# A change to a kernel

A Trainium2 kernel in raw Bass. Each change is traced through the code before it is run; then its result is given, and at the end why.

## The inputs

From the reference program:

~~~python
D_MODEL = 1024
BATCH = 1
SEQ = 512
DEPTH = 2
N_MEM = 256
HEAD_DIM = 64
ROPE_DIM = HEAD_DIM // 4
ROPE_THETA = 500000.0
RMS_EPS = 1e-6
N_TOK_HEADS = 12
N_MEM_HEADS = 4
MIX_WIDTH = (N_TOK_HEADS + N_MEM_HEADS) * HEAD_DIM
MEM_Q = N_MEM_HEADS * HEAD_DIM
D_FF = ((8 * D_MODEL // 3 + 255) // 256) * 256
Q_BLOCK = 128
DSA_KV_RANK = 128
DSA_NOPE = HEAD_DIM - ROPE_DIM
IDX_HEADS = 8
IDX_DIM = 64
DSA_TOPK_MAX = 256
DSA_COLS = [N_TOK_HEADS * HEAD_DIM, DSA_KV_RANK, ROPE_DIM,
            IDX_HEADS * IDX_DIM, IDX_DIM, IDX_HEADS, MEM_Q]
NSA_GROUPS = 2
NSA_HPG = N_TOK_HEADS // NSA_GROUPS
CMP_LEN = 32
CMP_STRIDE = 16
CMP_HIDDEN = 128
SLC_LEN = 64
SLC_TOP_MAX = 16
WIN = 512
NSA_Q_BLOCK = 64
FORCE_SCORE = 1e9
NSA_KV = NSA_GROUPS * HEAD_DIM
NSA_COLS = [N_TOK_HEADS * HEAD_DIM, NSA_KV, NSA_KV, NSA_KV, NSA_KV, NSA_KV, NSA_KV,
            N_TOK_HEADS * 3, MEM_Q]
N_A = (DEPTH + 1) // 2
N_B = DEPTH // 2
N_MIXERS = 2
N_GLA_LAYERS = (DEPTH + 1) // 2
def setup_inputs(seed=0):
    out = dict(first_inputs(seed))
    for name, value in second_inputs(seed + 1).items():
        if name != "x":
            out[name + "_2"] = value
    return out
def setup_inputs(seed=0):
    import zlib
    import numpy as np
    out = dict(_drawn_inputs(seed))
    spreads = {}
    factors = {'mem_norm': 8.0,
     'dsa_ckv_norm': 4.453,
     'nsa_cmp_pos_k': 64.0,
     'gla_b_gate_up_2': 8.0,
     'swa_sinks_2': 8.0,
     'ffn_norm': 3.913,
     'nsa_cmp_pos_v': 5.606,
     'nsa_cmp_k_w1': 4.038,
     'nsa_cmp_k_w2': 3.84}
    for name, (base, spread) in spreads.items():
        noise = np.random.default_rng([zlib.crc32(name.encode()), seed]).standard_normal(out[name].shape)
        drawn = base * np.exp(spread * noise) if base else spread * noise
        out[name] = __import__('jax').numpy.asarray(drawn.astype(out[name].dtype))
    for name, factor in factors.items():
        out[name] = (out[name] * factor).astype(out[name].dtype)
    return out
~~~

## The kernel

This version passes the check below. Parts that the changes do not touch are left out, as marked.

~~~python
from contextlib import ExitStack
import numpy as np
import concourse.bass as bass
from concourse import mybir
F32 = mybir.dt.float32
F32R = mybir.dt.float32r
BF16 = mybir.dt.bfloat16
I32 = mybir.dt.int32
ALU = mybir.AluOpType
ACT = mybir.ActivationFunctionType
AX = mybir.AxisListType
P = 128
SEQ, D, N_MEM, DEPTH = 512, 1024, 256, 2
KT = D // P
TT = SEQ // P
HD, ROPE = 64, 16
# ... lines 17 to 113 left out
PER_PAIR = {n: 18 if n.startswith("nsa") else 8 for n, _ in UNITS}
# ... lines 115 to 117 left out
def attention_unit(kind, u):
    if kind.startswith("nsa"):
# ... lines 120 to 122 left out
def compressed(kind, u):
    return kind.startswith("nsa") and u % 9 == 0
def slot_of(kind, u):
    return u % (9 if kind.startswith("nsa") else 8)
def moved_by_vector(kind, u):
    return not kind.startswith(("nsa", "swa")) and u % 4 == 1
def bank_of(kind, u):
    return u % (3 if kind.startswith("nsa") else 4)
def attention_stream(eng, passes, begin, pair_of_heads):
    for n, (kind, pairs, pair) in enumerate(passes):
        per = PER_PAIR[kind]
# ... lines 134 to 139 left out
        def at(u):
            if u < per:
                return kind, pair, u, pairs - 1
            return (follow[0], follow[2], u - per, 0) if follow else None
        pair_of_heads(per, at)
def heads_before(kind, u):
    return 8 * int(kind[3]) + u // TT
def key_tiles(kind, qt, branch):
    if kind.startswith("mem"):
        return list(range(N_MEM // P))
    if kind.startswith("swa"):
        return [qt - 1, qt] if qt else [0]
    return list(range(qt + 1))
def program(nc, A):
    with ExitStack() as ctx:
# ... lines 155 to 187 left out
        rinv = sb("rinv", [P, 9])
# ... lines 189 to 192 left out
        root, inv_root = rinv[:, 0:TT], oscale[:, 0:TT]
# ... lines 194 to 196 left out
        prob, probT = tmp, sq
# ... lines 198 to 248 left out
            o_tok1 = sb("o_tok1", [P, TT, D], where=s)
            with ExitStack() as s2:
                cmp_w1 = [sb(f"cmp_w1{c}", [P, CMP_PAIRS, P], where=s2) for c in "kv"]
                cmp_x = [sb(f"cmp_x{c}", [P, CMP_PAIRS, 2, N_CMP], where=s2) for c in "kv"]
            q_nsa = sb("q_nsa", [P, TOK_HEADS, SEQ], F32R, s)
        with ExitStack() as s:
            gq = sb("gq", [P, 4, SEQ], where=s)
            gk = sb("gk", [P, 4, SEQ], where=s)
            gv = sb("gv", [P, TT, D], where=s)
            gsilu = sb("gsilu", [P, KT, SEQ], where=s)
            gla_mask = sb("gla_mask", [P, P], I32, s)
            k_inv = sb("k_inv", [P, 4, SEQ], where=s)
            decay = sb("decay", [P, 4, N_CHUNK], where=s)
            with ExitStack() as s2:
                glr = sb("glr", [P, SEQ], where=s2)
                w_gate = sb("w_gate", [16, 4 * P], where=s2)
                g_ab = sb("g_ab", [P, SEQ], where=s2)
                g_la = sb("g_la", [P, SEQ], where=s2)
                g_cum = sb("g_cum", [P, SEQ], where=s2)
                g_exp = sb("g_exp", [P, SEQ], where=s2)
                g_inv = sb("g_inv", [P, SEQ], where=s2)
                g_end = sb("g_end", [P, SEQ], where=s2)
                g_reset = sb("g_reset", [P, SEQ], where=s2)
            k_endT = sb("k_endT", [P, 2, TT, P], where=s)
            state = sb("state", [P, 2, N_CHUNK, 2 * P], where=s)
            attT = sb("attT", [P, 2, TT, P], where=s)
            g_o = [gk, k_inv]
        with ExitStack() as s:
            sq_q = sb("sq_q", [P, KT, SEQ], where=s)
            sk = sb("sk", [P, 2, SEQ], where=s)
            sv = sb("sv", [P, TT, P], where=s)
            k_swa = [sb(f"k_swa_{part}", [P, 2, SEQ], F32R, s) for part in ("hi", "lo")]
            q_swa = sb("q_swa", [P, 2 * SWA_PAIRS, SEQ], F32R, s)
            q_stage2 = sb("q_stage2", [P, 2, SEQ], F32R, s)
            rawmax = sb("rawmax", [P, 9], where=s)
            sinkexp = sb("sinkexp", [P, 9], where=s)
            sink_shift = sb("sink_shift", [P, 9], where=s)
            o_tok2 = sb("o_tok2", [P, TT, D], where=s)
        with ExitStack() as s:
            m = sb("m", [P, KT, SEQ], where=s)
            with ExitStack() as s2:
                gained = sb("gained", [P, KT // 2, SEQ], where=s2)
            mact_hi = sb("mact_hi", [P, HALF_FT, SEQ], F32R, s)
# ... lines 292 to 297 stand in the diff
        def state_bank(n):
            return bank[2 + n % 6][:, 0:2 * P]
        consts_in, mem_in, x_in = sem("consts_in"), sem("mem_in"), [sem("x_in0"), sem("x_in1")]
        cmp_in, gla_in = sem("cmp_in"), sem("gla_in")
        raw_loaded = [sem(f"raw_loaded{b}") for b in range(RAW)]
        hi_ready, lo_ready = sem("hi_ready"), sem("lo_ready")
        chunks_used = sem("chunks_used")
        small_done = sem("small_done")
        evacuated = [sem(f"evacuated{b}") for b in range(2)]
        consts_made = sem("consts_made")
        sq_done, sq_added = sem("sq_done"), sem("sq_added")
        h_made, h_rounded = sem("h_made"), sem("h_rounded")
        h_ready = [sem("h_ready_even"), sem("h_ready_odd")]
        diag_ready, root_ready = sem("diag_ready"), sem("root_ready")
        late_sum, late_inverse, swa_biased = sem("late_sum"), sem("late_inverse"), sem("swa_biased")
        act_made, act_rounded, act_ready = sem("act_made"), sem("act_rounded"), sem("act_ready")
        gain_made = sem("gain_made")
        gain_rounded, gain_split = sem("gain_rounded"), [sem("gain_split_even"), sem("gain_split_odd")]
        gained_sq_done, gained_sq_added = sem("gained_sq_done"), sem("gained_sq_added")
        x_normed, m_scaled = sem("x_normed"), sem("m_scaled")
        x_added = [sem("x_added_even"), sem("x_added_odd")]
        ckv_normed, roped = sem("ckv_normed"), sem("roped")
        idx_ready, idx_relu, idx_weighed = sem("idx_ready"), sem("idx_relu"), sem("idx_weighed")
        idx_added, idx_chain = sem("idx_added"), sem("idx_chain")
        dsa_masked = sem("dsa_masked")
        q_staged, pos0_staged = sem("q_staged"), sem("pos0_staged")
        q_rounded, q_split, k_rounded, k_split = sem("q_rounded"), sem("q_split"), sem("k_rounded"), sem("k_split")
        scores_ready, max_ready, probs_ready = sem("scores_ready"), sem("max_ready"), sem("probs_ready")
        transposed, pv_done, o_done = sem("transposed"), sem("pv_done"), sem("o_done")
        probT_ready = [sem("probT_ready0"), sem("probT_ready1")]
        rawmax_ready, sum_ready, rinv_ready = sem("rawmax_ready"), sem("sum_ready"), sem("rinv_ready")
        sink_shifted, sink_ready = sem("sink_shifted"), sem("sink_ready")
        oscale_ready = sem("oscale_ready")
        cat_rounded = sem("cat_rounded")
        cmp_built, gelu_done = sem("cmp_built"), sem("gelu_done")
        g_absed, g_logged, g_cummed, g_exped, g_ended, g_gated = (sem("g_absed"), sem("g_logged"), sem("g_cummed"),
                                                                  sem("g_exped"), sem("g_ended"), sem("g_gated"))
        g_diffed, gds_ready, state_made = sem("g_diffed"), sem("gds_ready"), sem("state_made")
        go_made, go_rounded, go_split = sem("go_made"), sem("go_rounded"), sem("go_split")
        std_ready = sem("std_ready")
        dve_step, act_step = sem("dve_step"), sem("act_step")
        relu_done, stored = sem("relu_done"), sem("stored")
        def col(name, k=0):
# ... lines 341 to 376 left out
        def both_heads(kind, j, tile):
            q = split_queries(kind)[0]
            for hh in range(2):
                rows, others = slice(HD * hh, HD * hh + HD), slice(HD - HD * hh, P - HD * hh)
# ... lines 381 to 404 left out
        def _(pool):
# ... lines 406 to 420 left out
            def stage(hh, kind, pair, u, i):
                rows = slice(HD * hh, HD * hh + HD)
# ... lines 423 to 430 left out
                if kind.startswith("nsa"):
# ... lines 432 to 434 left out
                q, head, _ = split_queries(kind)
                src = q[:, bass.ds(head + hh + 2 * i, 1), :].rearrange("p a n -> p (a n)")
# ... lines 437 to 440 left out
            def add_sink(kind, pair, u, i):
                head, four = heads_before(kind, u), slice(slot_of(kind, u), slot_of(kind, u) + TT)
                pool.wait_ge(sink_ready, head + 1 + 2 * i)
                nc.gpsimd.tensor_tensor(oscale[:, four], psum_p[:, four], sinkexp[:, four], ALU.add).then_inc(sum_ready, 1)
            def pair_of_heads(per, at):
                for hh in range(2):
                    half = range(hh * per // 2, (hh + 1) * per // 2)
                    if at(0)[0].startswith("swa"):
# ... lines 449 to 453 left out
            def add_normed(name):
# ... lines 455 to 458 left out
                for k in range(1, KT, 2):
                    pool.wait_ge(m_scaled, KT * b + k + 1)
                    nc.gpsimd.tensor_tensor(x[:, k, :], x[:, k, :], tmp[:, k % 2, :], ALU.add).then_inc(x_added[1], 1)
# ... lines 462 to 483 left out
            def index_scores(qt):
# ... lines 485 to 491 left out
                for h in range(IDX_HEADS):
# ... lines 493 to 496 left out
                    nc.gpsimd.tensor_tensor(tile, tile, weighed[c % 2][:, 0:n], ALU.add).then_inc(idx_added, 1)
# ... lines 498 to 524 left out
        def _(pe):
# ... lines 526 to 530 left out
            def three(out, w, xs, first, last, swap=False):
                (wh, wl), (xh, xl) = w, xs
                for n, (a, b) in enumerate(((wh, xh), (wh, xl), (wl, xh))):
                    if swap:
                        a, b = b, a
                    r = nc.tensor.matmul(out, a, b, start=first and n == 0, stop=last and n == 2)
# ... lines 537 to 549 left out
            def column_tile(name, hs=(h_hi, h_lo), n=SEQ, last=True, norm=None, cat=None):
# ... lines 551 to 553 left out
                for k in range(0 if norm else KT):
                    if cat == "gla":
                        pe.wait_ge(go_split, k + 1)
                    elif cat:
# ... lines 558 to 635 left out
            def scores(kind, pair, u, i):
                hh, qt, br = attention_unit(kind, u)
                per, o, l = PER_PAIR[kind], HD * hh, int(kind[3]) if kind[3:] else 0
                g = UNIT0[kind] + pair * per + u
                out = score_bank[bank_of(kind, u)]
                if u % (per // 2) == 0:
                    pe.wait_ge(q_staged, STAGED[kind] + 2 * pair + hh + 1 + 2 * i)
                pe.wait_ge(probs_ready, g - kind.startswith("swa") + per * i)
                if compressed(kind, u):
                    nc.tensor.matmul(out[:, 0:P], ident_b[:, :], masks_b[:, 2 * P:3 * P], start=True, stop=False)
                    for a in range(TT):
                        r = nc.tensor.matmul(out[:, 32 * a:32 * a + N_CMP], q_pos0[o:o + HD, a * P:(a + 1) * P],
                                             k_cmp[o:o + HD, l * N_CMP:(l + 1) * N_CMP], start=False, stop=a == TT - 1)
                    r.then_inc(scores_ready, 1)
                    return
                kts = key_tiles(kind, qt, br)
                n = len(kts) * P
                if kind.startswith("mem"):
                    nc.tensor.matmul(out[:, 0:n], q_plain[o:o + HD, qt * P:(qt + 1) * P], k_mem[o:o + HD, l, pair, :],
                                     start=True, stop=True).then_inc(scores_ready, 1)
                    return
                q = staged(kind)[:, hh, qt * P:(qt + 1) * P]
                if kind == "dsa":
                    ks, mask = [k[:, 0:n] for k in k_dsa], dsa_mask[:, qt, 0:n]
                elif kind.startswith("swa"):
                    ks, mask = [k[:, l, kts[0] * P:(qt + 1) * P] for k in k_swa], masks_b[:, 2 * P - n:2 * P]
                else:
                    ks, mask = [k[:, 2 * (br - 1) + l, 0:n] for k in k_nsa], masks_b[:, P:2 * P]
                for part, k in enumerate(ks):
                    nc.tensor.matmul(out[:, 0:n], q, k, start=part == 0, stop=False)
                m0 = n - P if kind.startswith("nsa") else 0
                nc.tensor.matmul(out[:, m0:n], ident_b[:, :], mask, start=False, stop=True).then_inc(scores_ready, 1)
            def transposes(kind, pair, u, i):
                _, qt, br = attention_unit(kind, u)
                per = PER_PAIR[kind]
                g = UNIT0[kind] + pair * per + u
                pe.wait_ge(probs_ready, g + 3 + per * i)
                pe.wait_ge(probT_ready[g % 2], g // 2 + 1 + per // 2 * i)
                for n in range(1 if compressed(kind, u) else len(key_tiles(kind, qt, br))):
                    r = nc.tensor.transpose(probT_bank[g % 2][:, n * P:(n + 1) * P], prob[:, g % 2, n * P:(n + 1) * P], ident[:, :])
                r.then_inc(transposed, 1)
            def values(kind, pair, u, i):
                hh, qt, br = attention_unit(kind, u)
# ... lines 679 to 685 stand in the diff
                    return
                kts = key_tiles(kind, qt, br)
                for n, kt in enumerate(kts):
                    if kind == "dsa":
                        v = dsa_v[:, kt, :]
                    elif kind.startswith("mem"):
                        v = v_mem[:, l, kt, (2 * pair + hh) * HD:(2 * pair + hh + 1) * HD]
                    elif kind.startswith("swa"):
# ... lines 694 to 700 stand in the diff
                    scores(*at(u))
                for u in range(2):
                    transposes(*at(u))
            def pair_of_heads(per, at):
                for u in range(per):
                    if at(u + 4):
                        scores(*at(u + 4))
                    if at(u + 2):
                        transposes(*at(u + 2))
                    values(*at(u))
            def concat(prefix, kind, units):
                o_tok = output_of(kind)
                pe.wait_ge(o_done, 2 + units)
                for j in range(KT):
                    name = f"{prefix}.{j}"
                    bank_free(JOB[name])
                    for a in range(TT):
                        r = nc.tensor.transpose(of(name)[:, a * P:(a + 1) * P], o_tok[:, a, j * P:(j + 1) * P], ident[:, :])
                    r.then_inc(small_done, 1)
            def up(prefix, tiles, norm):
                n0, t0 = JOB[f"{prefix}.0"], CHUNK[f"{prefix}.0"]
                with pe.Fori(0, tiles // 4) as i:
                    for u in range(4):
                        bank_free(n0 + u, 4, i)
                        chunk_ready(t0 + u, 4, i)
                        out = bank[(n0 + u) % 2][:, :]
                        if u == 0:
                            r = after_norm(out, t0 + u, (h_hi, h_lo), norm)
                        else:
                            for k in range(KT):
                                r = three(out, slot(t0 + u, k), (h_hi[:, k, :], h_lo[:, k, :]), k == 0, k == KT - 1)
                        r.then_inc(chunks_used, 1)
            def down(prefix, hi, lo, tiles, per_tile, step, before):
                n0, t0 = JOB[f"{prefix}.0"], CHUNK[f"{prefix}.0"]
                with pe.Fori(0, KT // step) as i:
                    for j in range(step):
                        bank_free(n0 + j, step, i)
                        for c in range(per_tile):
                            t = t0 + j * per_tile + c
                            chunk_ready(t, step * per_tile, i)
                            ks_ = min(KT, tiles - c * KT)
                            for k in range(ks_):
# ... lines 743 to 748 left out
            pe.sem_inc(pv_done, 2)
# ... lines 750 to 912 left out
            for stage, h in GLA_STAGES:
                if stage == "gate":
                    column_tile(f"gg{h}")
                elif stage == "scores":
                    pe.wait_ge(g_gated, 12)
                    gla_scores(h)
                elif stage == "outputs":
                    gla_outputs(h)
                elif stage == "sum":
                    gla_sum(h)
                elif stage == "norm":
# ... lines 924 to 955 left out
        def _(act):
# ... lines 957 to 979 left out
            def deviation(job, n=SEQ, scale=1.0):
                if job == "sum.final":
                    wait_evacuated(act, job)
                    nc.scalar.activation(rinv[:, 0:2 * TT], oscale[:, 0:2 * TT], ACT.Sqrt, bias=eps[:, 0:1]).then_inc(root_ready, 1)
# ... lines 984 to 1021 left out
            def exponentials(kind, pair, u, i):
                _, qt, br = attention_unit(kind, u)
                per = PER_PAIR[kind]
                g, s4 = UNIT0[kind] + pair * per + u, slot_of(kind, u)
                act.wait_ge(max_ready, g + 1 + per * i)
                act.wait_ge(transposed, g + 1 + per * i)
                if compressed(kind, u):
                    nc.scalar.activation(prob[:, g % 2, 0:P], c_shift[:, :, :].rearrange("p a c -> p (a c)"), ACT.Exp).then_inc(probs_ready, 1)
                    return
                n = P * len(key_tiles(kind, qt, br))
                nc.scalar.activation(prob[:, g % 2, 0:n], score_bank[bank_of(kind, u)][:, 0:n], ACT.Exp, bias=nmax[:, s4:s4 + 1],
                                     accum_out=psum_p[:, s4:s4 + 1]).then_inc(probs_ready, 1)
                if kind.startswith("swa") and u % TT == TT - 1:
                    four = slice(s4 - TT + 1, s4 + 1)
                    act.wait_ge(sink_shifted, heads_before(kind, u) + 1 + 2 * i)
                    nc.scalar.activation(sinkexp[:, four], sink_shift[:, four], ACT.Exp).then_inc(sink_ready, 1)
            def move_transposed(kind, pair, u, i):
                _, qt, br = attention_unit(kind, u)
                per = PER_PAIR[kind]
                g, n = UNIT0[kind] + pair * per + u, P if compressed(kind, u) else P * len(key_tiles(kind, qt, br))
                act.wait_ge(transposed, g + 3 + per * i)
                act.wait_ge(pv_done, g + 1 + per * i)
                nc.scalar.activation(probT[:, g % 2, 0:n], probT_bank[g % 2][:, 0:n], ACT.Copy).then_inc(probT_ready[g % 2], 1)
# ... lines 1045 to 1110 left out
            act.sem_inc(probs_ready, 2)
            act.sem_inc(probT_ready[0], 1)
            for part in range(2):
                half = slice(part * KT // 2, (part + 1) * KT // 2)
# ... lines 1115 to 1162 left out
            for l in range(DEPTH):
                if l == 1:
# ... lines 1165 to 1180 left out
                    move("cmp_hv", cmp_hv[:, :, :, 0:N_CMP], hidden.unsqueeze(2).to_broadcast([P, 2, TT, N_CMP]), ACT.Gelu_apprx_tanh)
                    move("cmp_k", k_cmp[:, :], of("cmp_k")[:, 0:2 * N_CMP])
                    product("cmp_v")
                    for a in range(TT):
                        rows = slice(32 * a, 32 * a + 32)
# ... lines 1186 to 1244 left out
            for stage, h in GLA_STAGES:
                if stage == "gate":
                    move(f"gg{h}", gsilu[:, h, :], func=ACT.Silu)
                elif stage == "scores":
                    name = f"gket{h}"
                    move(name, k_endT[:, h % 2, :, :], of(name)[:, :].rearrange("p (a n) -> p a n", a=TT))
                elif stage == "outputs":
# ... lines 1252 to 1258 left out
                elif stage == "sum":
                    deviation(f"gosum{h}", scale=float(KT // 2))
                elif stage == "split":
# ... lines 1262 to 1301 left out
        def _(dve):
# ... lines 1303 to 1309 left out
            def add_square(k, name, n=SEQ, per=0, i=0):
# ... lines 1311 to 1313 left out
                nc.vector.tensor_tensor(sqacc[:, 0:n], sqacc[:, 0:n], sq[:, k % 2, 0:n], ALU.add).then_inc(sq_added, 1)
            def roots_on_diagonal(job, n=SEQ):
                a = n // P
                if job[4:] in ROOTED:
                    wait_product(dve, job)
                    nc.vector.tensor_tensor(inv_root[:, :], of(job)[:, 0:TT], eps_out[:, :], ALU.add).then_inc(evacuated[JOB[job] % 2], 1)
# ... lines 1320 to 1323 left out
            def on_diagonal(by_token, a=TT):
                nc.vector.scalar_tensor_tensor(diag[:, 0:a * P].rearrange("p (a n) -> p a n", a=a), ident[:, :].unsqueeze(1).to_broadcast([P, a, P]),
                                               float(D), by_token[:, 0:a].unsqueeze(2).to_broadcast([P, a, P]), ALU.mult, ALU.mult).then_inc(diag_ready, 1)
            def roots_of_two_norms():
                job = "sum.final"
                wait_product(dve, job)
                step(nc.vector.tensor_scalar(mean_sq[:, :], of(job)[:, 0:TT], EPS, None, ALU.add))
                step(nc.vector.reciprocal(mean_sq[:, :], mean_sq[:, :]))
                nc.vector.tensor_copy(oscale[:, 0:TT], of(job)[:, 0:TT])
                nc.vector.tensor_tensor(oscale[:, TT:2 * TT], of(job)[:, TT:2 * TT], mean_sq[:, :], ALU.mult).then_inc(evacuated[JOB[job] % 2], 1)
                dve.wait_ge(root_ready, ROOTED.index("final") + 1)
                step(nc.vector.reciprocal(oscale[:, 0:2 * TT], rinv[:, 0:2 * TT]))
                step(nc.vector.tensor_tensor(mean_sq[:, :], oscale[:, 0:TT], oscale[:, TT:2 * TT], ALU.mult))
# ... lines 1337 to 1343 left out
            def norm(name, src, hi, lo, rstd, n=SEQ):
                b = NORMS.index(name)
                def whole(k):
                    if k >= 4:
                        dve.wait_ge(h_ready[k % 2], KT // 2 * b + k // 2 - 1)
                    nc.vector.scalar_tensor_tensor(norm_tile(k)[:, 0:n], src[:, k, :], both_gains[:, k:k + 1] if name == "mixpre0" else col(name, k),
                                                   rstd, ALU.mult, ALU.mult).then_inc(h_made, 1)
# ... lines 1351 to 1363 left out
            def rope(name):
# ... lines 1365 to 1368 left out
                nc.vector.tensor_tensor(t[:, 0, :], raw, rope_c[:, :], ALU.mult).then_inc(dve_step, 1)
# ... lines 1370 to 1372 left out
                nc.vector.tensor_tensor(t[:, 1, :], of(job)[:, :], rope_s[:, :], ALU.mult).then_inc(evacuated[JOB[job] % 2], 1)
                dve.wait_ge(dve_step, steps[0])
                wait_evacuated(dve, job)
                nc.vector.tensor_tensor(out, t[:, 0, :], t[:, 1, :], ALU.add).then_inc(roped, 1)
            def index_top(qt):
                n = (qt + 1) * P
                tile = score[:, qt % 2, 0:n]
                if qt:
# ... lines 1381 to 1384 left out
                    nc.vector.tensor_scalar(dsa_mask[:, qt, 0:n], tile, -2e38, NEG, ALU.is_gt, ALU.mult).then_inc(dsa_masked, 1)
                else:
                    nc.vector.tensor_copy(dsa_mask[:, 0, 0:P], masks[:, P:2 * P]).then_inc(dsa_masked, 1)
            def rest_of_queries(kind, j, tile):
                dve.wait_ge(q_rounded, 2 * (split_queries(kind)[2] + j) + 2)
                for part, hi, lo in both_heads(kind, j, tile):
                    nc.vector.tensor_tensor(lo, part, hi.bitcast(F32), ALU.subtract).then_inc(q_split, 1)
            def rest_of_keys(n, raw, hi, lo):
                dve.wait_ge(k_rounded, n + 1)
                nc.vector.tensor_tensor(lo, raw, hi.bitcast(F32), ALU.subtract).then_inc(k_split, 1)
            def maximum(kind, pair, u, i):
                _, qt, br = attention_unit(kind, u)
                per, group = PER_PAIR[kind], int(kind[3]) if kind[3:] else 0
                g, s4 = UNIT0[kind] + pair * per + u, slot_of(kind, u)
                dve.wait_ge(scores_ready, g + 1 + per * i)
                if compressed(kind, u):
                    src = score_bank[bank_of(kind, u)][:, 0:P].rearrange("p (a c) -> p a c", a=TT)
                    r0 = 2 * (6 * group + u // 9)
                    nc.vector.tensor_reduce(c_max[:, :, 0], src, AX.X, ALU.max).then_inc(rawmax_ready, 1)
                    dve.wait_ge(rawmax_ready, r0 + 1 + 4 * i)
                    nc.vector.tensor_scalar(c_max[:, :, 0], c_max[:, :, 0], NEG / 10, None, ALU.max).then_inc(rawmax_ready, 1)
                    dve.wait_ge(rawmax_ready, r0 + 2 + 4 * i)
                    nc.vector.tensor_tensor(c_shift[:, :, :], src, c_max[:, :, :].to_broadcast([P, TT, 32]), ALU.subtract).then_inc(max_ready, 1)
                    return
                src = score_bank[bank_of(kind, u)][:, 0:P * len(key_tiles(kind, qt, br))]
                if kind.startswith("swa"):
                    r0 = 24 + g - UNIT0["swa0"]
                    nc.vector.tensor_reduce(rawmax[:, s4:s4 + 1], src, AX.X, ALU.max, negate=True).then_inc(rawmax_ready, 1)
                    dve.wait_ge(rawmax_ready, r0 + 1 + per * i)
                    head = 8 * group + u // 4 + 2 * i
                    nc.vector.tensor_tensor(nmax[:, s4:s4 + 1], rawmax[:, s4:s4 + 1], nsinks[:, bass.ds(head, 1)], ALU.min).then_inc(max_ready, 1)
                    if u % TT == TT - 1:
                        four = slice(s4 - TT + 1, s4 + 1)
                        dve.wait_ge(max_ready, g + 1 + per * i)
                        nc.vector.tensor_scalar(sink_shift[:, four], nmax[:, four], sinks[:, bass.ds(head, 1)], None, ALU.add).then_inc(sink_shifted, 1)
                else:
                    nc.vector.tensor_reduce(nmax[:, s4:s4 + 1], src, AX.X, ALU.max, negate=True).then_inc(max_ready, 1)
            def move_transposed(kind, pair, u, i):
                _, qt, br = attention_unit(kind, u)
                per = PER_PAIR[kind]
                g, n = UNIT0[kind] + pair * per + u, P if compressed(kind, u) else P * len(key_tiles(kind, qt, br))
                dve.wait_ge(transposed, g + 3 + per * i)
                dve.wait_ge(pv_done, g + 1 + per * i)
                nc.vector.tensor_copy(probT[:, g % 2, 0:n], probT_bank[g % 2][:, 0:n]).then_inc(probT_ready[g % 2], 1)
            def output(kind, pair, u, i):
                hh, qt, br = attention_unit(kind, u)
# ... lines 1431 to 1437 stand in the diff
                else:
                    of_head = bass.ds(((6 if nsa else 8) * group + hh) * HD + P * i, HD)
                gate, gate2 = (bass.ds((6 * group + hh) * 3 + br + 6 * i, n) for n in (1, 2))
                r1 = g if g < UNIT0["nsa0"] else g - (UNIT0["mem1"] - UNIT0["nsa0"])
                if compressed(kind, u):
                    r0 = 6 * group + u // 9
                    dve.wait_ge(pv_done, g + 3 + per * i)
                    nc.vector.tensor_scalar(c_scale[:, :, 0], out[:, TT * HD:TT * HD + TT], 1e-30, None, ALU.max).then_inc(sum_ready, 1)
                    dve.wait_ge(sum_ready, r0 + 1 + 2 * i)
                    r2 = 10 * (3 * group) + 5 * (u // 9)
                    nc.vector.reciprocal(c_scale[:, :, 0], c_scale[:, :, 0]).then_inc(oscale_ready, 1)
                    dve.wait_ge(oscale_ready, 2 * r2 + 1 + 20 * i)
                    nc.vector.tensor_tensor(c_scale[:, :, :], c_scale[:, :, :], gates[:, :, gate], ALU.mult).then_inc(oscale_ready, 1)
                    dve.wait_ge(oscale_ready, 2 * r2 + 2 + 20 * i)
# ... lines 1452 to 1466 stand in the diff
                else:
                    factor = oscale[:, s4:s4 + 1]
                    if br == 1:
                        r2 = 10 * (3 * group) + 5 * (u // 9) + (u % 9 + 1) // 2
                        dve.wait_ge(probs_ready, g + 4 + per * i)
                        nc.vector.reciprocal(rinv[:, s4:s4 + 2], psum_p[:, s4:s4 + 2]).then_inc(oscale_ready, 1)
                        dve.wait_ge(oscale_ready, 2 * r2 + 1 + 20 * i)
                        nc.vector.tensor_tensor(oscale[:, s4:s4 + 2], rinv[:, s4:s4 + 2], gates[:, qt, gate2], ALU.mult).then_inc(oscale_ready, 1)
                        dve.wait_ge(oscale_ready, 2 * r2 + 2 + 20 * i)
                dve.wait_ge(pv_done, g + 3 + per * i)
                if nsa:
                    dve.wait_ge(o_done, g + 2 + per * i)
                    nc.vector.scalar_tensor_tensor(o_tok[:, qt, of_head], out[:, 0:HD], factor, o_tok[:, qt, of_head], ALU.mult, ALU.add).then_inc(o_done, 1)
                else:
                    nc.vector.tensor_scalar(o_tok[:, qt, of_head], out[:, 0:HD], factor, None, ALU.mult).then_inc(o_done, 1)
            def attention_begin(at):
                for u in range(4):
                    maximum(*at(u))
# ... lines 1485 to 1496 stand in the diff
            def concat(prefix, n):
                for j in range(KT):
                    name = f"{prefix}.{j}"
                    dve.wait_ge(cat_rounded, KT * n + j + 1)
                    nc.vector.tensor_tensor(h_lo[:, j, :], of(name)[:, :], h_hi[:, j, :].bitcast(F32), ALU.subtract).then_inc(evacuated[JOB[name] % 2], 1)
            def up_gated(l):
                n0, t0 = JOB[f"up{l}.0"], CHUNK[f"up{l}.0"]
                with dve.Fori(0, FT // 2) as i:
                    for f in range(2):
                        c = FT * l + f
                        b = n0 + 2 * f + 1
                        dve.wait_ge(chunks_used, t0 + 2 * f + 2 + 4 * i)
                        dve.wait_ge(evacuated[(b - 1) % 2], (b - 1) // 2 + 1 + 2 * i)
                        nc.vector.tensor_tensor(tmp[:, f, :], sq[:, f, :], bank[b % 2][:, :], ALU.mult).then_inc(act_made, 1)
                        dve.wait_ge(act_made, c + 1 + 2 * i)
                        dve.sem_inc(evacuated[b % 2], 1)
                        dve.wait_ge(act_rounded, c + 1 + 2 * i)
                        j = bass.ds(2 * i + f, 1)
                        nc.vector.tensor_tensor(act_lo[:, j, :].rearrange("p a n -> p (a n)"), tmp[:, f, :],
                                                act_hi[:, j, :].rearrange("p a n -> p (a n)").bitcast(F32), ALU.subtract).then_inc(act_ready, 1)
            def up_relu(l, half):
                n0, t0 = JOB[f"mup{l}{half}.0"], CHUNK[f"mup{l}{half}.0"]
                c0, r0 = 2 * FT + HALF_FT * (2 * l + half), HALF_FT * (2 * l + half)
                with dve.Fori(0, HALF_FT // 4) as i:
                    for f in range(4):
                        b = n0 + f
                        dve.wait_ge(relu_done, r0 + f + 1 + 4 * i)
                        nc.vector.tensor_tensor(tmp[:, f % 2, :], sq[:, f % 2, :], bank[b % 2][:, :], ALU.mult).then_inc(act_made, 1)
                        dve.wait_ge(act_made, c0 + f + 1 + 4 * i)
                        dve.sem_inc(evacuated[b % 2], 1)
                        dve.wait_ge(act_rounded, c0 + f + 1 + 4 * i)
                        j = bass.ds(4 * i + f, 1)
                        nc.vector.tensor_tensor(mact_lo[:, j, :].rearrange("p a n -> p (a n)"), tmp[:, f % 2, :],
                                                mact_hi[:, j, :].rearrange("p a n -> p (a n)").bitcast(F32), ALU.subtract).then_inc(act_ready, 1)
            def down(prefix, per_tile, step_, name, dst, add):
                n0, t0 = JOB[f"{prefix}.0"], CHUNK[f"{prefix}.0"]
                zero_sum(name)
                if name == "final":
                    nc.vector.memset(spare[:, :], 0.0).then_inc(gained_sq_added, 2)
                with dve.Fori(0, KT // step_) as i:
                    for j in range(step_):
                        b = bank[(n0 + j) % 2][:, :]
                        d = dst[:, bass.ds(step_ * i + j, 1), :].rearrange("p a n -> p (a n)")
                        dve.wait_ge(chunks_used, t0 + (j + 1) * per_tile + step_ * per_tile * i)
                        ins = nc.vector.tensor_tensor(d, d, b, ALU.add) if add else nc.vector.tensor_copy(d, b)
                        ins.then_inc(evacuated[(n0 + j) % 2], 1)
                        add_square(j, name, per=step_, i=i)
                        if name == "final":
                            dve.wait_ge(gained_sq_done, j + 1 + step_ * i)
                            dve.wait_ge(gained_sq_added, j + 2 + step_ * i)
                            nc.vector.tensor_tensor(spare[:, :], spare[:, :], tmp[:, j % 2, :], ALU.add).then_inc(gained_sq_added, 1)
            dve.sem_inc(o_done, 2)
# ... lines 1549 to 1558 left out
            of_final, of_next = (slice(GAINS.index(n) * KT, (GAINS.index(n) + 1) * KT) for n in ("final", "mixpre0"))
            nc.vector.tensor_tensor(both_gains[:, :], cols[:, of_final], cols[:, of_next], ALU.mult)
            nc.vector.tensor_copy(ident_b[:, :], ident[:, :])
            nc.vector.tensor_copy(masks_b[:, :], masks[:, :])
            nc.vector.tensor_scalar(nsinks[:, :], sinks[:, :], -1.0, None, ALU.mult).then_inc(consts_made, 1)
            index_top(0)
            rstd = inverse("ckvsum")
            nc.vector.scalar_tensor_tensor(ckv_n[:, :], ckv[:, :], col("ckv"), rstd, ALU.mult, ALU.mult).then_inc(ckv_normed, 1)
# ... lines 1567 to 1593 left out
            for l in range(DEPTH):
                if l == 1:
# ... lines 1596 to 1602 left out
                    for c, s_ in enumerate("kv"):
                        for g in range(2):
# ... lines 1605 to 1607 left out
                            for half in range(2):
                                rows = slice(HD * half, HD * half + HD)
                                tok = src[rows, half:half + 16 * (N_CMP - 1) + 2 * (CMP_PAIRS - 1) + 1]
                                out = cmp_x[c][rows, :, g, :]
                                pos = cmp_pos[c][rows, :].unsqueeze(2).to_broadcast([HD, CMP_PAIRS, N_CMP])
                                win = bass.AP(tok.tensor, tok.offset, [tok.ap[0], [2, CMP_PAIRS], [16, N_CMP]])
                                ins = nc.vector.tensor_tensor(out, win, pos, ALU.add)
# ... lines 1615 to 1631 left out
                for j in range(KT):
                    name = f"wo{l}.{j}"
                    wait_product(dve, name)
                    nc.vector.tensor_tensor(x[:, j, :], x[:, j, :], of(name)[:, :], ALU.add).then_inc(evacuated[JOB[name] % 2], 1)
# ... lines 1636 to 1646 left out
            for k in range(KT):
                nc.vector.scalar_tensor_tensor(x[:, k, :], x[:, k, :], col("final", k), of("inv.x")[:, :], ALU.mult, ALU.mult).then_inc(x_normed, 1)
# ... lines 1649 to 1652 left out
            for h in range(4):
                name = f"gz{h}"
                dve.wait_ge(g_absed, h + 1)
                nc.vector.tensor_scalar(g_la[:, :], of(name)[:, :], col(f"gla_b{h}"), 0.0, ALU.add, ALU.min).then_inc(evacuated[JOB[name] % 2], 1)
# ... lines 1657 to 1660 left out
                nc.vector.tensor_tensor_scan(g_cum[:, :], g_reset[:, :], g_la[:, :], 0.0, ALU.mult, ALU.add).then_inc(g_cummed, 1)
                dve.wait_ge(g_cummed, 2 * h + 2)
                cum = g_cum[:, :].rearrange("p (n c) -> p n c", c=GLA_CHUNK)
                last = cum[:, :, GLA_CHUNK - 1:GLA_CHUNK].to_broadcast([P, N_CHUNK, GLA_CHUNK])
# ... lines 1665 to 1668 left out
                nc.vector.scalar_tensor_tensor(gq[:, h, :], gq[:, h, :], float(P) ** -0.5, g_exp[:, :], ALU.mult, ALU.mult).then_inc(g_gated, 1)
                nc.vector.tensor_tensor(k_inv[:, h, :], gk[:, h, :], g_inv[:, :], ALU.mult).then_inc(g_gated, 1)
                dve.wait_ge(g_exped, 3 * h + 3)
                nc.vector.tensor_tensor(gk[:, h, :], gk[:, h, :], g_end[:, :], ALU.mult).then_inc(g_gated, 1)
# ... lines 1673 to 1675 left out
            def gla_scores(h):
                name = f"gatt{h}"
                wait_product(dve, name)
                nc.vector.copy_predicated(attT[:, h % 2, :, :], gla_mask[:, :].unsqueeze(1).to_broadcast([P, TT, P]),
                                          of(name)[:, :].rearrange("p (a n) -> p a n", a=TT)).then_inc(evacuated[JOB[name] % 2], 1)
                for n in range(N_CHUNK - 1):
# ... lines 1682 to 1685 left out
                    if n:
                        dve.wait_ge(state_made, (N_CHUNK - 2) * h + n)
                        ins = nc.vector.scalar_tensor_tensor(state[:, h % 2, n + 1, :], state[:, h % 2, n, :], decay[:, h, n:n + 1], state_bank(n),
                                                             ALU.mult, ALU.add)
# ... lines 1690 to 1695 left out
            def gla_norm(h):
                wait_product(dve, f"goinv{h}")
                rstd = of(f"goinv{h}")
                for j in range(2):
                    step(nc.vector.scalar_tensor_tensor(tmp[:, j, :], g_o[j][:, h, :], col(f"gla_n{j}"), rstd[:, :], ALU.mult, ALU.mult))
# ... lines 1701 to 1703 left out
                    nc.vector.tensor_tensor(gsilu[:, 2 * h + j, :], tmp[:, j, :], gsilu[:, 2 * h + j, :], ALU.mult).then_inc(go_made, 1)
# ... lines 1705 to 1709 left out
            for stage, h in GLA_STAGES:
                if stage == "scores":
                    gla_scores(h)
                elif stage == "sum":
                    roots_on_diagonal(f"gosum{h}")
                elif stage == "norm":
                    gla_norm(h)
                elif stage == "split":
                    gla_split(h)
            for l in range(DEPTH):
                if l == 1:
# ... lines 1721 to 1728 left out
                    def projected(name, n, out, bias, *scale):
                        wait_product(dve, name)
                        nc.vector.tensor_tensor(out, of(name)[:, :], spare[:, :], ALU.mult).then_inc(evacuated[JOB[name] % 2], 1)
                        wait_evacuated(dve, name)
                        nc.vector.tensor_scalar(out, out, bias, *(scale or [None]), *([ALU.add] + [ALU.mult] * len(scale))).then_inc(swa_biased, 1)
# ... lines 1734 to 1746 left out
                for j in range(KT):
# ... lines 1748 to 1751 left out
                    else:
                        ins = nc.vector.tensor_scalar(m[:, j, :], of(name)[:, :], col("swa_b_out", j), None, ALU.add)
                    ins.then_inc(evacuated[JOB[name] % 2], 1)
                    add_square(j, f"mixpost{l}")
                def add_normed(name):
# ... lines 1757 to 1759 left out
                    def scaled(k):
                        if b or k >= 2:
                            dve.wait_ge(x_added[k % 2], KT // 2 * b + k // 2)
                        nc.vector.scalar_tensor_tensor(tmp[:, k % 2, :], m[:, k, :], col(name, k), rstd, ALU.mult, ALU.mult).then_inc(m_scaled, 1)
                    def rest_of_gained(k):
                        dve.wait_ge(gain_rounded, KT * GAINED.index(follow) + k + 1)
                        nc.vector.scalar_tensor_tensor(h_lo[:, k, :], x[:, k, :], col(follow, k), h_hi[:, k, :].bitcast(F32),
                                                       ALU.mult, ALU.subtract).then_inc(gain_split[0], 1)
                    scaled(0)
                    for k in range(0, KT, 2):
                        scaled(k + 1)
                        dve.wait_ge(m_scaled, KT * b + k + 1)
                        nc.vector.tensor_tensor(x[:, k, :], x[:, k, :], tmp[:, 0, :], ALU.add).then_inc(x_added[0], 1)
# ... lines 1773 to 1781 left out
                for half in range(2):
                    up_relu(l, half)
                    if half:
                        wait_product(dve, f"sum.mlppre{l}")
                        nc.vector.tensor_scalar(mean_sq[:, :], of(f"sum.mlppre{l}")[:, 0:TT], EPS, None, ALU.add).then_inc(
                            evacuated[JOB[f"sum.mlppre{l}"] % 2], 1)
                        wait_evacuated(dve, f"sum.mlppre{l}")
                        step(nc.vector.scalar_tensor_tensor(eps_out[:, :], mean_sq[:, :], EPS, mean_sq[:, :], ALU.mult, ALU.mult))
# ... lines 1790 to 1808 left out
def weight_stream(v):
# ... lines 1810 to 1828 left out
    for l in range(DEPTH):
# ... lines 1830 to 1835 left out
        for half in range(2):
            f = slice(half * D_FF2 // 2, (half + 1) * D_FF2 // 2)
# ... lines 1838 to 1900 left out
~~~

## The check

Each version is built for the chip and then run in the instruction-level simulator with its race detector on. The run must end, and the outputs must be finite and agree with the reference within bounds. A version can fail by a data race, a semaphore race, a deadlock, NaN or inf, wrong values, a read of memory that it has not written, or a refusal by the build. The simulator fills memory that was never written with NaN and refuses most reads of bytes that still belong to an earlier tile.

## Change 1, to the kernel above

~~~diff
--- before.py
+++ after.py
@@ -292,6 +292,10 @@
             mact_lo = sb("mact_lo", [P, HALF_FT, SEQ], F32R, s)
         bank = [ctx.enter_context(nc.psum_tensor(f"bank{b}", [P, SEQ], F32)) for b in range(8)]
         score_bank, probT_bank, o_bank = bank[2:4] + bank[0:2], bank[4:6], bank[6:8]
+        def output_place(kind, u, g):
+            if kind.startswith("swa"):
+                return o_bank[g // TT % 2][:, HD * (u % TT):HD * (u % TT + 1)]
+            return o_bank[g % 2][:, 0:HD]
         def index_bank(n):
             return bank[2 + n % 6]
         late_sum_bank, late_inverse_bank = bank[6], bank[7]
@@ -679,7 +683,10 @@
                 per, l = PER_PAIR[kind], int(kind[3]) if kind[3:] else 0
                 g = UNIT0[kind] + pair * per + u
                 pe.wait_ge(probT_ready[g % 2], g // 2 + 2 + per // 2 * i)
-                pe.wait_ge(o_done, g + 1 + per * i)
+                if not kind.startswith("swa"):
+                    pe.wait_ge(o_done, g + 1 + per * i)
+                elif u % TT == 0:
+                    pe.wait_ge(o_done, g - 2 + per * i)
                 if compressed(kind, u):
                     r = nc.tensor.matmul(o_bank[g % 2][:, 0:TT * HD + TT], probT[:, g % 2, 0:P], v_cmp[:, l, :], start=True, stop=True)
                     r.then_inc(pv_done, 1)
@@ -694,7 +701,7 @@
                         v = sv[:, kt, l * HD:(l + 1) * HD]
                     else:
                         v = v_nsa[:, kt, (br - 1) * P + l * HD:(br - 1) * P + (l + 1) * HD]
-                    r = nc.tensor.matmul(o_bank[g % 2][:, 0:HD], probT[:, g % 2, n * P:(n + 1) * P], v, start=n == 0, stop=n == len(kts) - 1)
+                    r = nc.tensor.matmul(output_place(kind, u, g), probT[:, g % 2, n * P:(n + 1) * P], v, start=n == 0, stop=n == len(kts) - 1)
                 r.then_inc(pv_done, 1)
             def attention_begin(at):
                 for u in range(4):
@@ -1431,7 +1438,7 @@
                 per, o_tok, group = PER_PAIR[kind], output_of(kind), int(kind[3]) if kind[3:] else 0
                 g, s4 = UNIT0[kind] + pair * per + u, slot_of(kind, u)
                 nsa, swa = kind.startswith("nsa"), kind.startswith("swa")
-                out = o_bank[g % 2]
+                out = o_bank[g // TT % 2] if swa else o_bank[g % 2]
                 if kind.startswith("mem"):
                     c = (TOK_HEADS + 2 * pair + hh) * HD
                     of_head = slice(c, c + HD)
@@ -1452,15 +1459,21 @@
                     nc.vector.tensor_tensor(o_tok[:, :, of_head], out[:, 0:TT * HD].rearrange("p (a n) -> p a n", a=TT),
                                             c_scale[:, :, :].to_broadcast([P, TT, HD]), ALU.mult).then_inc(o_done, 1)
                     return
-                dve.wait_ge(probs_ready, g + 3 + per * i)
                 if swa:
-                    if u % TT == 0:
-                        head, four = heads_before(kind, u), slice(s4, s4 + TT)
+                    four = slice(s4 - TT + 2, s4 + 2) if u % TT == TT - 2 else slice(s4 - TT + 1, s4 + 1)
+                    head = heads_before(kind, u)
+                    if u % TT == TT - 2:
                         dve.wait_ge(sum_ready, 12 + head + 1 + 2 * i)
                         nc.vector.reciprocal(rinv[:, four], oscale[:, four]).then_inc(rinv_ready, 1)
+                    if u % TT == TT - 1:
                         dve.wait_ge(rinv_ready, UNIT0["swa0"] - (UNIT0["mem1"] - UNIT0["nsa0"]) + head + 1 + 2 * i)
-                    factor = rinv[:, s4:s4 + 1]
-                elif not nsa:
+                        dve.wait_ge(pv_done, g + 3 + per * i)
+                        nc.vector.tensor_tensor(o_tok[:, :, of_head], out[:, 0:TT * HD].rearrange("p (a n) -> p a n", a=TT),
+                                                rinv[:, four].rearrange("p (a b) -> p a b", b=1).to_broadcast([P, TT, HD]),
+                                                ALU.mult).then_inc(o_done, TT)
+                    return
+                dve.wait_ge(probs_ready, g + 3 + per * i)
+                if not nsa:
                     nc.vector.reciprocal(rinv[:, s4:s4 + 1], psum_p[:, s4:s4 + 1]).then_inc(rinv_ready, 1)
                     dve.wait_ge(rinv_ready, r1 + 1 + per * i)
                     factor = rinv[:, s4:s4 + 1]
@@ -1485,12 +1498,9 @@
                 if moved_by_vector(at(1)[0], 1):
                     move_transposed(*at(1))
             def pair_of_heads(per, at):
-                swa = at(0)[0].startswith("swa")
                 for u in range(per):
-                    if at(u + 4) and not (swa and u % TT == 1):
+                    if at(u + 4):
                         maximum(*at(u + 4))
-                    if at(u + 5) and swa and u % TT == 0:
-                        maximum(*at(u + 5))
                     if at(u + 2) and moved_by_vector(at(u + 2)[0], at(u + 2)[2]):
                         move_transposed(*at(u + 2))
                     output(*at(u))
~~~

### Trace

1. The hunks.
- Hunk 1: new `output_place`. For swa it returns `o_bank[g // TT % 2]`, columns `HD * (u % TT)` onward, 64 wide. Other kinds are unchanged.
- Hunk 2: PE `values`. For swa the `o_done` wait is kept only at `u % TT == 0`, with value `g - 2 + per * i`.
- Hunk 3: the value matmuls write `output_place(kind, u, g)`.
- Hunk 4: DVE `output` takes `out` from `o_bank[g // TT % 2]` for swa.
- Hunk 5: swa `output`. The reciprocal into `rinv[:, four]` moves to `u % 4 == 2`. One `tensor_tensor` at `u % 4 == 3` writes `o_tok` and adds 4 to `o_done`. The `probs_ready` wait is gone for swa.
- Hunk 6: DVE `pair_of_heads` issues `maximum(u + 4)` on every u.

2. Numbers. TT = 4, HD = 64, per = 8 for swa. G is the running unit, `g + per * i`. Seeds: `o_done` 2, `pv_done` 2, `probs_ready` 2. After value unit G, `pv_done` = G + 3, which matches the passing wait `g + 3`. Is `UNIT0["swa0"]` a multiple of 4? All passes have 8 units per pair except nsa with 18. The code has `r0 = 6 * group + u // 9` with two groups, which gives 12 heads × 9 = 108 units, a multiple of 4. So `g % 4 == u % 4`, and `8 * i` leaves `g // 4 % 2` unchanged. Head hh = 0 uses bank 6 or 7, hh = 1 the other, and PE and DVE use the same expression.

3. Four groups in one bank. Unit u writes columns 64·(u % 4) with `start=n == 0`. The Trainium skill, PSUM — Partial Sum Buffer, states that a first matmul clears the written-bits of the whole bank but leaves the data. Each unit's one or two matmuls (`[qt - 1, qt] if qt else [0]`) are consecutive, so no two groups are open together. The earlier columns keep their sums until the read. 256 fp32 columns fit the 512 of a bank.

4. Bank reuse, PE against DVE. With S = `UNIT0["swa0"]`, `o_done` is S + 2 once all earlier units are out, then S + 6, S + 10 and so on. At G = S + 4m the PE waits for G − 2 = S + 4m − 2, which is S + 2 + 4(m − 1): heads 0 to m − 2 have been read.
- m = 2: wait S + 6, head 0 read, and head 0 used the same bank.
- Last head, m = 15: wait S + 58, head 13 read.
- Each awaited value is one the counter really takes.
- m = 1: wait S + 2, all earlier passes are out.
- m = 0: wait S − 2, looser than the old S + 1. Whether the earlier users of banks 6 and 7 are already ordered depends on lines left out; `scores` waits on `q_staged` first.
- The total is still 8 per pair, so `concat`'s `2 + units` holds.
- The DVE read waits `pv_done` ≥ G + 3 at the head's last unit, when the PE has moved to the other bank.

5. Shapes. At `u % 4 == 2`, s4 = 2 gives `slice(0, 4)` and s4 = 6 gives `slice(4, 8)`. At `u % 4 == 3`, s4 = 3 gives `slice(0, 4)` and s4 = 7 gives `slice(4, 8)`. These match `add_sink`'s slots. The `tensor_tensor` has one PSUM input and one SBUF input, with a free shape of 4 × 64 on all operands, legal on the vector engine. `rinv` is written at u = 2 and read at u = 3 behind `rinv_ready`, still one increment per head.

6. Can DVE deadlock? At u = 2 the DVE has issued `maximum` up to unit 6 and waits `sum_ready` for head 0. That needs `sink_ready`, hence `exponentials(3)`, hence `max_ready` ≥ 4 (issued in `attention_begin`), `transposed` ≥ G + 1 and `sink_shifted`. None of these needs `o_done`. `maximum(6)` needs `scores(6)`, which waits `probs_ready` ≥ G − 1: with seed 2, exponentials of unit G − 4 = 2. The PE reaches it after `values(1)`, whose only `o_done` wait lay at unit S. At u = 3, `maximum(7)` needs `scores(7)`, issued after `values(2)`, and `pv_done` needs `values(3)`. At u = 6, `sum_ready` for head 1 needs `exponentials(7)`, then `transposes(5)`, issued at PE u = 3. The printed waits form no cycle.

7. `nmax` reuse. `maximum(G + 8)` rewrites slot s4 after `scores_ready` ≥ G + 9. `scores(G + 8)` waited for exponentials of G + 4, whose increment follows the read by `exponentials(G)` in ACT's FIFO. The DVE's own read in `sink_shift` is followed by waits on later DVE increments. This is ordered by `scores`' wait.

8. `psum_p` reuse. Pool's `add_sink` for head 0 reads slots 0–3. ACT's `exponentials(S + 8)` rewrites slot 0 through `accum_out`. What orders the two? ACT waits `max_ready` ≥ G + 1, from `maximum(8)`, issued at u = 4. That is after the DVE's `sum_ready` wait at u = 2. For head 1 the wait is at u = 6, and slot 4 is rewritten by unit 12, whose maximum comes at next-pair u = 0. Both chains run through the `sum_ready` wait.

9. `sinkexp` and `sink_shift`. ACT rewrites `sinkexp[0:4]` at unit 11, after `sink_shifted` from `maximum(11)` at u = 7, again behind the u = 2 wait. That same wait proves ACT's read of `sink_shift[0:4]` complete, through `sink_ready`, before the DVE rewrites it at u = 7.

10. `oscale` and `rinv`. Pool rewrites `oscale[0:4]` for head 2 after `sink_ready`, which follows `maximum(11)` at u = 7. The reciprocal that read it completed at the `rinv_ready` wait of u = 3. For head 1 the wait is at u = 7, and `maximum(15)` comes at next-pair u = 3. `rinv[0:4]` is read at u = 3 and rewritten at next-pair u = 2. Between them, at u = 7, stands `pv_done` ≥ G + 3, but `values(4..7)` waited only for the previous head's `o_done`. Both are DVE instructions, and intervening waits on later DVE increments (`rawmax_ready` in `maximum(8)`, `rinv_ready` at u = 7) order them, since that skill page gives the vector queue as strict FIFO.

11. The removed `probs_ready` wait. It guarded the read of `psum_p`, which the swa path on DVE does not read. `pv_done` ≥ G + 3 implies it anyway, through `probT_ready` and `transposed`. Score banks: `scores(G + 4)` waits for `exponentials(G)`, which followed `maximum(G)`. The removed early `maximum(u + 5)` carried no wait of its own beyond those now issued one trip later, and the order of `max_ready` increments is unchanged.

12. Pass boundary. `at(u)` runs into the following pass. From swa0 to swa1, G and `heads_before` (8 + u // 4) run on, and step 4's arithmetic holds unchanged. A following non-swa pass is not visible; the pass list is left out. Such a unit would wait `o_done` ≥ G + 1, reached at the last head's jump.

13. Weighing. The printed lines show no fault. The riskiest new access is the PE's rewrite of a head's bank after the batched read, closed by `pe.wait_ge(o_done, g - 2 + per * i)`. Next is ACT's rewrite of `psum_p`, closed by the `sum_ready` wait at `u % TT == TT - 2`. What remains open is the first swa unit's looser wait and the left-out Pool and ACT orders. The version is expected to pass.

Verdict before the run: it passes the check (chance of passing: 77 in 100).

### Result

The version passed the check.

## Why change 1 passed

A near version failed with a data race:

~~~text
PsumBankConflict: PSUM bank conflict (core 0): DVE READ(bank6) and the earlier PE WRITE(bank6) both use PSUM bank 6, partitions 0-31, and nothing orders them: the earlier instruction is PE instruction #9253 and engine DVE is only synchronized with PE instructions through #9243.
Prior Instruction I-8054 :  PE Matmult out=[dt.float32@bank6_set+64:[[512, 128], [1, 64]]] in=[dt.float32@sv_set+256:[[512, 128], [1, 64]], dt.float32@sq_set+128:[[1024, 128], [1, 128]]] start_tensor_calc=False stop_tensor_calc=True tile_size=(128, 128) tile_position=(0, 0)  update:S[pv_done]++1
[cut]
~~~

From that version to this one (the hunks that bear on the fault; 3 others are left out):

~~~diff
--- before.py
+++ after.py
@@ -293,7 +293,8 @@
         bank = [ctx.enter_context(nc.psum_tensor(f"bank{b}", [P, SEQ], F32)) for b in range(8)]
         score_bank, probT_bank, o_bank = bank[2:4] + bank[0:2], bank[4:6], bank[6:8]
-        def output_place(kind, g):
-            first = HD * (g // 2 % 2) if kind.startswith("swa") else 0
-            return o_bank[g % 2][:, first:first + HD]
+        def output_place(kind, u, g):
+            if kind.startswith("swa"):
+                return o_bank[g // TT % 2][:, HD * (u % TT):HD * (u % TT + 1)]
+            return o_bank[g % 2][:, 0:HD]
         def index_bank(n):
             return bank[2 + n % 6]
@@ -683,5 +684,8 @@
                 g = UNIT0[kind] + pair * per + u
                 pe.wait_ge(probT_ready[g % 2], g // 2 + 2 + per // 2 * i)
-                pe.wait_ge(o_done, g + 1 - 2 * kind.startswith("swa") + per * i)
+                if not kind.startswith("swa"):
+                    pe.wait_ge(o_done, g + 1 + per * i)
+                elif u % TT == 0:
+                    pe.wait_ge(o_done, g - 2 + per * i)
                 if compressed(kind, u):
                     r = nc.tensor.matmul(o_bank[g % 2][:, 0:TT * HD + TT], probT[:, g % 2, 0:P], v_cmp[:, l, :], start=True, stop=True)
@@ -1435,5 +1439,5 @@
                 g, s4 = UNIT0[kind] + pair * per + u, slot_of(kind, u)
                 nsa, swa = kind.startswith("nsa"), kind.startswith("swa")
-                out = o_bank[g % 2] if compressed(kind, u) else output_place(kind, g)
+                out = o_bank[g // TT % 2] if swa else o_bank[g % 2]
                 if kind.startswith("mem"):
                     c = (TOK_HEADS + 2 * pair + hh) * HD
@@ -1456,13 +1460,19 @@
                                             c_scale[:, :, :].to_broadcast([P, TT, HD]), ALU.mult).then_inc(o_done, 1)
                     return
-                dve.wait_ge(probs_ready, g + 3 + per * i)
                 if swa:
-                    if u % TT == 0:
-                        head, four = heads_before(kind, u), slice(s4, s4 + TT)
+                    four = slice(s4 - TT + 2, s4 + 2) if u % TT == TT - 2 else slice(s4 - TT + 1, s4 + 1)
+                    head = heads_before(kind, u)
+                    if u % TT == TT - 2:
                         dve.wait_ge(sum_ready, 12 + head + 1 + 2 * i)
                         nc.vector.reciprocal(rinv[:, four], oscale[:, four]).then_inc(rinv_ready, 1)
+                    if u % TT == TT - 1:
                         dve.wait_ge(rinv_ready, UNIT0["swa0"] - (UNIT0["mem1"] - UNIT0["nsa0"]) + head + 1 + 2 * i)
-                    factor = rinv[:, s4:s4 + 1]
-                elif not nsa:
+                        dve.wait_ge(pv_done, g + 3 + per * i)
+                        nc.vector.tensor_tensor(o_tok[:, :, of_head], out[:, 0:TT * HD].rearrange("p (a n) -> p a n", a=TT),
+                                                rinv[:, four].rearrange("p (a b) -> p a b", b=1).to_broadcast([P, TT, HD]),
+                                                ALU.mult).then_inc(o_done, TT)
+                    return
+                dve.wait_ge(probs_ready, g + 3 + per * i)
+                if not nsa:
                     nc.vector.reciprocal(rinv[:, s4:s4 + 1], psum_p[:, s4:s4 + 1]).then_inc(rinv_ready, 1)
                     dve.wait_ge(rinv_ready, r1 + 1 + per * i)
~~~

The riskiest place is the sharing of `o_bank` between the PE's value matmuls and the DVE's read. The deciding rule comes from the Trainium skill, PSUM — Partial Sum Buffer: two engines on one bank × quadrant collide even at different columns. The message applies the same rule.

The near version put units g and g + 2 into `o_bank[g % 2]` at columns 0 and 64 and waited `o_done` ≥ g − 1. With the seed of 2, that covers only the read of unit g − 4. So unit 2 could be written while unit 0, in the same bank, was still unread. The message shows a PE write at `bank6_set+64` from `sv_set+256`, which is key tile 2. This is likely unit 2 of swa0 against the DVE's read for unit 0, whose `pv_done` wait covers unit 0 only.

This version gives a whole head one bank, `o_bank[g // TT % 2]`. The DVE reads it once, at `u % TT == TT - 1`, behind `dve.wait_ge(pv_done, g + 3 + per * i)`, which covers all four units. The PE returns two heads later, behind `pe.wait_ge(o_done, g - 2 + per * i)`. For head 2 that is `UNIT0["swa0"]` + 6, reached only by head 0's `then_inc(o_done, TT)`. Behaviour on a chip: not run.

The trace in hindsight. The forecast was right, and step 4 decided it; its counts S + 6 and S + 58 hold.

Step 10 is false in "`values(4..7)` waited only for the previous head's `o_done`": `values(4)` waits S + 2, which covers only the earlier passes (in later pairs, the head two back), and `values(5..7)` have no `o_done` wait. For `rinv[0:4]` a chain through the PE exists as well: `values(8)` waits `o_done` ≥ S + 6, `scores(13)` follows, and `maximum(13)` waits `scores_ready` before the rewrite.

Steps 2 and 12 rested on the left-out unit tables, steps 6, 8 and 9 on left-out Pool and ACT orders. The pass settles these, and the looser wait S − 2, for the simulator only.

To carry over. When a change packs several matmul results into one PSUM bank or loosens the wait before the PE rewrites it, check per bank, not per column range, that every PE write is ordered against every DVE read of that bank in both directions.
